# A change to a kernel

A Trainium2 kernel in Tile for eight cores. Each change is traced through the code before it is run; then its result is given, and at the end why.

## The inputs

From the reference program:

~~~python
D_MODEL = 1024
BATCH = 1
SEQ = 1024
DEPTH = 2
N_META = 16
BLOCK = 128
MLA_HEADS = 4
Q_LORA = 256
KV_LORA = 256
QK_NOPE = 128
QK_ROPE = 64
QK_HEAD = QK_NOPE + QK_ROPE
V_HEAD = 128
MLA_WIDTH = MLA_HEADS * V_HEAD
RET_HEADS = 4
RET_HEAD = 128
RET_WIDTH = RET_HEADS * RET_HEAD
MIX_WIDTH = MLA_WIDTH + RET_WIDTH
IN_SIZES = (Q_LORA, KV_LORA, QK_ROPE, RET_WIDTH, RET_WIDTH, RET_WIDTH, RET_WIDTH)
N_IN = sum(IN_SIZES)
D_FF = -(-(8 * D_MODEL) // (3 * 256)) * 256
ROPE_BASE = 10000.0
EPS = 1e-6
NEG_INF = -1e30
kernel_name = "hybrid_mla_retention_swiglu"
_drawn_inputs = setup_float32
def setup_float32(seed: int = 0) -> dict:
    key = jax.random.key(0)
    ks = jax.random.split(key, 20)
    def w(k, shape, fan_in):
        return jax.random.normal(k, shape, jnp.float32) * fan_in ** -0.5
    def gain(k, shape):
        return 1.0 + 0.02 * jax.random.normal(k, shape, jnp.float32)
    return {
        "x": jax.random.normal(ks[0], (BATCH, SEQ, D_MODEL), jnp.float32),
        "meta_tokens": jax.random.normal(ks[1], (N_META, D_MODEL), jnp.float32),
        "attn_norm_g": gain(ks[2], (DEPTH, D_MODEL)),
        "w_in": w(ks[3], (DEPTH, D_MODEL, N_IN), D_MODEL),
        "q_a_norm_g": gain(ks[4], (DEPTH, Q_LORA)),
        "w_q_b": w(ks[5], (DEPTH, Q_LORA, MLA_HEADS * QK_HEAD), Q_LORA),
        "kv_a_norm_g": gain(ks[6], (DEPTH, KV_LORA)),
        "w_kv_b": w(ks[7], (DEPTH, KV_LORA, MLA_HEADS * (QK_NOPE + V_HEAD)), KV_LORA),
        "q_norm_g": gain(ks[8], (DEPTH, QK_HEAD)),
        "k_norm_g": gain(ks[9], (DEPTH, QK_HEAD)),
        "mla_out_norm_g": gain(ks[10], (DEPTH, MLA_WIDTH)),
        "ret_norm_g": gain(ks[11], (DEPTH, RET_WIDTH)),
        "ret_norm_b": 0.02 * jax.random.normal(ks[12], (DEPTH, RET_WIDTH), jnp.float32),
        "w_out": w(ks[13], (DEPTH, MIX_WIDTH, D_MODEL), MIX_WIDTH),
        "ffn_norm_g": gain(ks[14], (DEPTH, D_MODEL)),
        "w_gate_up": w(ks[15], (DEPTH, D_MODEL, 2 * D_FF), D_MODEL),
        "w_down": w(ks[16], (DEPTH, D_FF, D_MODEL), D_FF),
    }
def setup_float32(seed=0):
    import zlib
    import numpy as np
    out = dict(_drawn_inputs(seed))
    spreads = {}
    factors = {'q_a_norm_g': 4.605,
     'q_norm_g': 4.995,
     'k_norm_g': 4.458,
     'mla_out_norm_g': 3.331,
     'ret_norm_g': 6.061,
     'ret_norm_b': 5.621,
     'ffn_norm_g': 3.393}
    for name, (base, spread) in spreads.items():
        noise = np.random.default_rng([zlib.crc32(name.encode()), seed]).standard_normal(out[name].shape)
        drawn = base * np.exp(spread * noise) if base else spread * noise
        out[name] = __import__('jax').numpy.asarray(drawn.astype(out[name].dtype))
    for name, factor in factors.items():
        out[name] = (out[name] * factor).astype(out[name].dtype)
    return out
def setup_inputs():
    return {k: jnp.asarray(v).astype(jnp.bfloat16) for k, v in setup_float32(0).items()}
~~~

## The kernel

This version passes the check below. Parts that the changes do not touch are left out, as marked.

~~~python
import ml_dtypes
import numpy as np
import concourse.bass as bass
import concourse.tile as tile
from concourse import mybir
from concourse.replica_groups import get_hbm_peer
F32 = mybir.dt.float32
BF = mybir.dt.bfloat16
FH = mybir.dt.float16
ACT = mybir.ActivationFunctionType
ALU = mybir.AluOpType
AX = mybir.AxisListType
ALL = ("core_a", "core_b", "hbm")
GROUPS = [list(range(8))]
T = 130
EPS = 1e-6
NEG = -1e30
def input_shard_spec():
    return {"x": (None, ALL, None), "meta_tokens": (ALL, None)}
def host_tables():
    gam = 1.0 - 2.0 ** (-5.0 - np.arange(4, dtype=np.float64))
    lg = np.log(gam)
# ... lines 23 to 30 left out
    def ang(dim, pos):
        inv = (10000.0 ** (-np.arange(0, dim, 2, dtype=np.float32) / np.float32(dim))).astype(np.float32)
        return (pos.astype(np.float32)[:, None] * inv[None, :]).astype(np.float32)
    for c in range(8):
# ... lines 35 to 37 left out
        rope[c, :, 0] = np.tile(np.cos(am).T, (4, 1))
        rope[c, :, 1] = np.tile(np.sin(am).T, (4, 1))
        rope[c, :, 2] = np.tile(np.cos(ar).T, (2, 1))
        rope[c, :, 3] = np.tile(np.sin(ar).T, (2, 1))
# ... lines 42 to 88 left out
def kernel(tc, ins, outs):
    nc = tc.nc
    V, S, G, P, SY = nc.vector, nc.scalar, nc.gpsimd, nc.tensor, nc.sync
# ... lines 92 to 96 left out
    with ExitStack() as st:
        cp = st.enter_context(tc.sbuf_pool(name="cst", bufs=1))
        wp = st.enter_context(tc.sbuf_pool(name="wts", bufs=1))
        ap_ = st.enter_context(tc.sbuf_pool(name="act", bufs=1))
        pp = st.enter_context(tc.psum_pool(name="ps", bufs=1))
        def mm(shape=(128, 512), dt=F32, n=None):
            return pp.tile(list(shape), dt, name="mm", tag="mm", bufs=8)
        SH = {"kh16": ("x16", 2), "rv16": ("x16", 2), "qh16": ("x16", 2), "rk_": ("rn", 1), "rqn": ("rn", 1), "sqn": ("sqn", 1),
              "sqn2": ("sqn", 1), "xt": ("b2k", 2), "mt": ("b2k", 2), "sq": ("b2k", 2), "om": ("b2k", 2), "hT": ("hg", 1), "identf": ("on", 2),
              "sS0": ("aa", 1), "sS1": ("hg", 1)}
        def act(name, shape, dt, bufs=1):
            tag, bufs = SH.get(name, (name, bufs))
            return ap_.tile(list(shape), dt, name=name, tag=tag, bufs=bufs)
        def bc(ap, shape):
            return ap.to_broadcast(list(shape))
        st.enter_context(tc.manual_schedule(engines={mybir.EngineType.PE, mybir.EngineType.Activation, mybir.EngineType.DVE, mybir.EngineType.SP}))
        ones = cp.tile([128, 768], BF, name="ones")
        S.dma_start(out=ones[:], in_=tabs["ones"][:, :])
        xt = act("xt", [128, 1024], BF)
        SY.dma_start(out=xt[:], in_=ins["x"][0])
        dum = cp.tile([128, 512], BF, name="dum")
        V.memset(dum[:], 0.0)
        epsc = cp.tile([128, 2], F32, name="epsc")
        V.memset(epsc[:, 0:1], EPS)
        V.memset(epsc[:, 1:2], 192 * EPS)
        def warm(n):
            pw = mm([128, 512])
            for i in range(n):
                P.matmul(pw[:], dum[:, 0:128], dum[:], start=True, stop=True)
        ga1 = cp.tile([16, 128], BF, name="ga1")
        SY.dma_start(out=ga1[:], in_=ins["attn_norm_g"].rearrange("l (k p) -> (l k) p", p=128))
        mt = act("mt", [2, 1024], BF)
        S.dma_start(out=mt[:], in_=ins["meta_tokens"][:, :])
        S.preload_act_table_set("natural_log_exp_and_others")
        rope = cp.tile([128, 4, T], F32, name="rope")
        G.dma_start(out=rope[:].rearrange("p a t -> p (a t)"), in_=tabs["rope"][bass.ds(pid * 128, 128), :])
        ga2 = cp.tile([12, 256], BF, name="ga2")
        V.memset(ga2[:], 0.0)
        gb = cp.tile([40, 128], BF, name="gb")
        off = {"k_norm_g": 8, "q_norm_g": 10}
        S.dma_start(out=ga2[0:4, 0:128], in_=ins["kv_a_norm_g"].rearrange("l (k p) -> (l k) p", p=128))
        SY.dma_start(out=ga2[8:10, 0:192], in_=ins["k_norm_g"][:, :])
        mats = cp.tile([128, 640], FH, name="mats")
        S.dma_start(out=mats[:], in_=tabs["mats"][:, :])
        pc = cp.tile([128, 172], F32, name="pc")
        G.dma_start(out=pc[:], in_=tabs["percore"][bass.ds(pid * 128, 128), :])
        mask = cp.tile([128, 1024], BF, name="mask")
        G.dma_start(out=mask[:], in_=tabs["mask"][bass.ds(pid * 128, 128), :])
        S.dma_start(out=ga2[4:8, 0:128], in_=ins["q_a_norm_g"].rearrange("l (k p) -> (l k) p", p=128))
        S.dma_start(out=ga2[10:12, 0:192], in_=ins["q_norm_g"][:, :])
        cst = cp.tile([128, 1536], FH, name="cst")
# ... lines 148 to 161 left out
        qrz = cp.tile([128, 4, T], FH, name="qrz")
        V.memset(qrz[:], 0.0)
        pmz2 = cp.tile([128, 2, 128], FH, name="pmz2")
        V.memset(pmz2[:], 0.0)
        qmz = cp.tile([128, 3, 4, 32], FH, name="qmz")
        V.memset(qmz[:], 0.0)
        sz = cp.tile([128, 2, 128], FH, name="sz")
        V.memset(sz[:], 0.0)
        mallv = cp.tile([128, 512], FH, name="mallv")
        G.memset(mallv[:], 0.0)
        diag = cp.tile([128, 32, 128], FH, name="diag")
        def gains(nm, g_, n, w_=1):
            gf = cp.tile([128, w_, n], F32, name=nm + "f")
# ... lines 175 to 182 left out
        h = cp.tile([128, 8, T], F32, name="h")
# ... lines 184 to 190 left out
        V.tensor_copy(out=h[:, 0:4, 0:128], in_=pst[0][:])
        S.copy(h[:, 4:8, 0:128], pst[1][:])
        V.tensor_copy(out=h[:, :, 128:130], in_=psm[:])
        GN = gains("ga1", ga1, 16)
        def ring(name, shape, tag="ring", bufs=7):
            return wp.tile(list(shape), BF, name=name, tag=tag, bufs=bufs)
        queue = []
        def wdma(out, in_, after=None):
            d = SY.dma_start(out=out, in_=in_)
            queue.append(d)
            if after is not None:
                tc.add_manual_dep(d.ins, after.ins.name, mybir.DependencyInfo(mybir.DependencyClass.Sync, mybir.DependencyReason.DATA),
                                  reason="behind the exchange")
            if len(queue) > 3:
                tc.add_manual_dep(d.ins, queue[-4].ins.name, mybir.DependencyInfo(mybir.DependencyClass.Sync, mybir.DependencyReason.DATA),
                                  reason="bounded queue")
        def wload(l):
            w = {"late": [], "later": []}
            win = ins["w_in"][l].rearrange("(k p) n -> p k n", p=128)
            wa = wp.tile([128, 8, 576], BF, name="wa", tag="wa", bufs=1)
            wdma(wa[:, :, 256:576], win[:, :, 256:576])
            wkv = wp.tile([128, 2, 1024], BF, name="wkv", tag="wkv", bufs=1)
            wdma(wkv[:], ins["w_kv_b"][l].rearrange("(k p) n -> p k n", p=128))
            wdma(wa[:, :, 0:256], win[:, :, 0:256])
            wq = wp.tile([128, 2, 768], BF, name="wq", tag="wq", bufs=1)
            w["a"], w["kv"], w["q"] = wa, wkv, wq
            for i, nm in ((1, "rk"), (2, "rv"), (0, "rq"), (3, "rg")):
                t = ring("w" + nm, [128, 8, 512])
                w[nm] = t
                def rload(k, after=None, t=t, i=i):
                    wdma(t[:, k:k + 4], win[:, k:k + 4, 576 + 512 * i:1088 + 512 * i], after)
                if l == 0 and nm != "rk":
                    w["late"] += [lambda after=None, f=rload: f(0, after), lambda after=None, f=rload: f(4, after)]
                    if nm == "rq":
                        w["late"].append(lambda after=None: wdma(cst[:], tabs["cst"][:, :]))
                else:
                    rload(0)
                    rload(4)
                if nm == "rk":
                    wqs = ins["w_q_b"][l].rearrange("(k p) (h d) -> p k h d", p=128, h=4)
                    for k in range(2):
                        wdma(wq[:, k, 0:512].rearrange("p (h d) -> p h d", h=4), wqs[:, k, :, 0:128])
                        wdma(wq[:, k, 512:768].rearrange("p (h d) -> p h d", h=4), wqs[:, k, :, 128:192])
            wo = ins["w_out"][l].rearrange("(k p) n -> p k n", p=128)
            for i in range(2):
                t = ring("wo%d" % i, [128, 4, 1024])
                w["o%d" % i] = t
                kk = 4 * i
                for k in (0, 2):
                    f = lambda after=None, t=t, k=k, kk=kk: wdma(t[:, k:k + 2], wo[:, kk + k:kk + k + 2, :])
                    if l == 0:
                        w["later"].append(f)
                    else:
                        f()
            return w
        def fload(l, w, after):
            tags = {"g5": ("kt", 1), "g6": ("vu", 2), "g7": ("vu", 2), "d4": ("kt", 1)}
            wg = ins["w_gate_up"][l].rearrange("(k p) n -> p k n", p=128)
            if l == 0:
                tags = {"g5": ("kt", 1), "d1": ("vu", 2), "d2": ("vu", 2)}
                for i in range(6):
                    n = 256 if i < 5 else 128
                    t = ring("wg%d" % i, [128, 8, 512], *tags.get("g%d" % i, ("ring", 7)))
                    wdma(t[:, :, 0:n], wg[:, :, bass.ds(half + 256 * i, n)], after if i == 0 else None)
# ... lines 255 to 283 left out
        def powm(o, i, eps):
            S.activation(o, i, ACT.Ln, bias=epsc[:, 0:1] if eps == EPS else epsc[:, 1:2])
            S.activation(o, o, ACT.Exp, scale=-0.5)
        GRP = ((0, 3), (3, 3), (6, 2))
        class Norm:
            def __init__(self, gain, TT):
                self.gain, self.TT = gain, TT
                self.hg = act("hg", [128, 8, T], F32)
                self.sq = act("sq", [128, 8, T], BF)
                self.ps = None
            def feed(self, a, n):
                S.activation(self.sq[:, a:a + n, 0:self.TT], h[:, a:a + n, 0:self.TT], ACT.Square)
            def sums(self, a, n):
                if self.ps is None:
                    self.ps = mm([128, T])
                for k in range(a, a + n):
                    P.matmul(self.ps[:, 0:self.TT], o1024, self.sq[:, k, 0:self.TT], start=k == 0, stop=k == 7)
            def scale(self, a, n, eng):
                eng.tensor_tensor(self.hg[:, a:a + n, 0:self.TT], h[:, a:a + n, 0:self.TT],
                                bc(self.gain[:, a:a + n].unsqueeze(2), [128, n, self.TT]), op=ALU.mult)
            def finish(self):
                TT = self.TT
# ... lines 306 to 314 left out
                return hn
        def lin(ps, w, c0, n, src, t0, t1):
            for k in range(8):
                P.matmul(ps, w[:, k, c0:c0 + n], src[:, k, t0:t1], start=k == 0, stop=k == 7)
# ... lines 319 to 326 left out
        for l in range(2):
            first = l == 0
            TQ = T if first else 128
            hn = na.finish()
            KT = wp.tile([128, 2, 8, 3, T], FH, name="KT", tag="kt", bufs=1)
            VA = wp.tile([128, 8, 512], FH, name="VA", tag="vu", bufs=2)
            UA = wp.tile([128, 8, 528], FH, name="UA", tag="vu", bufs=2)
            ko, qo = off["k_norm_g"], off["q_norm_g"]
            go, bo = off["ret_norm_g"] + 4 * l, off["ret_norm_b"] + 4 * l
            def two(t, j, TT):
                if isinstance(t, list):
                    return t[j][:, :, 0:TT]
                return t[:, j, 0:2 * T].rearrange("p (a t) -> p a t", a=2)[:, :, 0:TT]
            def linear(w_, nm_, TT, js, pb):
                for j in js:
                    for i in range(2):
                        lin(two(pb, j, TT)[:, i], w_[nm_], 256 * j + 128 * i, 128, hn, 0, TT)
# ... lines 344 to 371 left out
            if first:
                V.tensor_copy(out=ga2[:, 192:256], in_=ga2[:, 128:192])
                GA = gains("ga2", ga2, 12, 2)
# ... lines 375 to 419 left out
            def q_sum():
                for j in range(2):
                    psq = mm([128, 2, T])
                    for i in range(2):
                        P.matmul(psq[:, i, 0:TQ], o1, sqn2[:, 2 * j + i, 0:TQ], start=True, stop=False)
                        P.matmul(psq[:, i, 0:TQ], opar[i], sqr[:, j, 0:TQ], start=False, stop=True)
                    powm(rqn[:, 2 * j:2 * j + 2, 0:TQ], psq[:, :, 0:TQ], 192 * EPS)
# ... lines 427 to 474 left out
            with tc.collective(replica_groups=GROUPS, shared_outs=[KT[:], VA[:], mallv[:]], sems=4, stream="kv") as cc:
# ... lines 476 to 482 left out
                for j in range(2):
                    cc.wait_inc(cc.sems[j], inc[j], acquire=[KT[:, j]])
                cc.wait_inc(cc.sems[3], i3, acquire=[mallv[:]])
                cc.wait_inc(cc.sems[2], inc[2], acquire=[VA[:]])
            for i, f in enumerate(w["late"]):
                f(klast if i == 1 else None)
            def rk_lin(j):
                if j or first:
                    while len(prk) <= j:
                        prk.append(mm([128, 2, T]))
                    linear(w, "rk", T, (j,), prk)
            def rk_copy(j):
                S.copy(kh16[:, 2 * j:2 * j + 2, :], two(prk, j, T))
            def rot(src, j, TT):
                pr = mm([128, 2, T])
                for i in range(2):
                    P.matmul(pr[:, i, 0:TT], r128T, src[:, 2 * j + i, 0:TT], start=True, stop=True)
                return pr
# ... lines 501 to 507 left out
            def rv_lin(j):
                pv_ = mm([128, 2, T])
                for i in range(2):
                    lin(pv_[:, i], w["rv"], 256 * j + 128 * i, 128, hn, 0, T)
                S.copy(rv16[:, 2 * j:2 * j + 2, :], pv_[:])
# ... lines 513 to 515 left out
            def u_k():
                pkt = mm([128, 4, 128], FH)
                for i in range(4):
                    P.transpose(pkt[:, i, :], kh[:, i, 0:128], ident)
                V.tensor_tensor(kz[:], pkt[:], bc(zeta.unsqueeze(2), [128, 4, 128]), op=ALU.mult)
# ... lines 521 to 528 left out
            def u_send():
# ... lines 530 to 533 left out
                with tc.collective(replica_groups=GROUPS, shared_outs=[UA[:]], sems=1, stream="u") as cc:
                    i2 = cc.remote_dma_broadcast_einops(UA[:], usend[:], remote_sem=cc.sems[0], repeat="R p f -> S p R f")
                    cc.wait_inc(cc.sems[0], i2, acquire=[UA[:]])
                for i, f in enumerate(w["later"]):
                    f(ucp if i == 0 else None)
# ... lines 539 to 543 left out
            srt = act("srt", [128, 4, 128], FH)
            def rq_lin(j):
                ps = mm([128, 2, T])
                for i in range(2):
                    lin(ps[:, i, 0:TQ], w["rq"], 256 * j + 128 * i, 128, hn, 0, TQ)
                S.copy(qh16[:, 2 * j:2 * j + 2, 0:TQ], ps[:, :, 0:TQ])
            def rq_rot(j):
                pr = rot(qh16, j, TQ)
                t1 = act("t1", [128, 2, T], F32, bufs=2)
                t2 = act("t2", [128, 2, T], F32, bufs=2)
                (V if first else G).tensor_tensor(t1[:, :, 0:TQ], qh16[:, 2 * j:2 * j + 2, 0:TQ], bc(rope[:, 2:3, 0:TQ], [128, 2, TQ]), op=ALU.mult)
                V.tensor_tensor(t2[:, :, 0:TQ], pr[:, :, 0:TQ], bc(rope[:, 3:4, 0:TQ], [128, 2, TQ]), op=ALU.mult)
                V.tensor_tensor(qh[:, 2 * j:2 * j + 2, 0:TQ], t1[:, :, 0:TQ], t2[:, :, 0:TQ], op=ALU.add)
                G.tensor_tensor(qx[:, 2 * j:2 * j + 2], qh[:, 2 * j:2 * j + 2, 0:128], xi.rearrange("p (h t) -> p h t", h=4)[:, 2 * j:2 * j + 2],
                                op=ALU.mult)
            def rg_lin(j):
                ps = mm([128, 2, T])
                for i in range(2):
                    lin(ps[:, i, 0:TQ], w["rg"], 256 * j + 128 * i, 128, hn, 0, TQ)
                return lambda: V.tensor_scalar(sg[:, 2 * j:2 * j + 2, 0:TQ], ps[:, :, 0:TQ], -40.0, None, op0=ALU.max)
            def silu_gate(j):
                th = act("th", [128, 2, T], F32, bufs=2)
                sj = sg[:, 2 * j:2 * j + 2, 0:TQ]
                S.activation(th[:, :, 0:TQ], sj, ACT.Exp, scale=-1.0)
                S.activation(th[:, :, 0:TQ], th[:, :, 0:TQ], ACT.Ln, bias=1.0)
                S.activation(th[:, :, 0:TQ], th[:, :, 0:TQ], ACT.Exp, scale=-1.0)
                G.tensor_tensor(sj, th[:, :, 0:TQ], sj, op=ALU.mult)
                G.tensor_tensor(sgb[:, 2 * j:2 * j + 2, 0:TQ], sj, bc(GB[:, bo + 2 * j:bo + 2 * j + 2].unsqueeze(2), [128, 2, TQ]), op=ALU.mult)
                G.tensor_tensor(sj, sj, bc(GB[:, go + 2 * j:go + 2 * j + 2].unsqueeze(2), [128, 2, TQ]), op=ALU.mult)
            def inner():
                psr = mm([128, 4, 128])
                for i in range(4):
                    P.matmul(psr[:, i, :], kh[:, i, 0:128], qh[:, i, 0:128], start=True, stop=True)
                V.tensor_tensor(srt[:], psr[:], dec.rearrange("p (h t) -> p h t", h=4), op=ALU.mult)
# ... lines 578 to 585 left out
            hd = {}
            def metascores(j):
                psm_ = mm([128, 2, 16])
                for i in range(2):
                    hh = 2 * j + i
                    P.matmul(psm_[:, i, :], qn[:, hh, 0:128], KT[:, j, :, i, 128:130], start=True, stop=False)
                    P.matmul(psm_[:, i, :], qrz[:, hh, 0:128], KT[:, j, :, 2, 128:130], start=False, stop=True)
                V.tensor_reduce(mx[:, 2 * j:2 * j + 2], psm_[:], axis=AX.X, op=ALU.max)
                S.copy(smm[:, 2 * j:2 * j + 2], psm_[:])
            def scores(hh):
                mh = act("mh", [128, 2], F32, bufs=2)
                sS = act("sS%d" % (hh % 2), [128, 1024], F32)
                for a in range(2):
                    pS = mm([128, 512])
                    P.matmul(pS[:], qn[:, hh, 0:128], KT[:, hh // 2, 4 * a:4 * a + 4, hh % 2, 0:128], start=True, stop=False)
                    P.matmul(pS[:], qrz[:, hh, 0:128], KT[:, hh // 2, 4 * a:4 * a + 4, 2, 0:128], start=False, stop=True)
                    V.tensor_tensor_reduce(out=sS[:, 512 * a:512 * a + 512], in0=pS[:], in1=mask[:, 512 * a:512 * a + 512], scale=1.0,
                                           scalar=mx[:, hh:hh + 1], op0=ALU.add, op1=ALU.max, accum_out=mh[:, a:a + 1])
                V.tensor_scalar(nb[:, hh:hh + 1], mh[:, 1:2], mh[:, 0:1], -sc, op0=ALU.max, op1=ALU.mult)
                hd["S", hh] = sS
            def probs(hh):
                pr_ = act("pr_", [128, 1024], FH, bufs=2)
                S.activation(pr_[:], hd["S", hh][:], ACT.Exp, bias=nb[:, hh:hh + 1], scale=sc, accum_out=ssum[:, hh:hh + 1])
                S.activation(pmz2[:, hh % 2, 0:16], smm[:, hh, :], ACT.Exp, bias=nb[:, hh:hh + 1], scale=sc, accum_out=ssum[:, 4 + hh:5 + hh])
                s_ = ssum[:, hh:hh + 1]
                hd["P", hh] = pr_
            def turn(hh):
                pT = mm([128, 8, 128], FH)
                for i in range(8):
                    P.transpose(pT[:, i, :], hd["P", hh][:, 128 * i:128 * i + 128], ident)
                pX = mm([128, 128], FH)
                P.transpose(pX[:], pmz2[:, hh % 2, :], ident)
                pt = act("pt", [128, 8, 128], FH, bufs=2)
                V.tensor_copy(out=pt[:], in_=pT[:])
                ptm = act("ptm", [128, 128], FH, bufs=2)
                V.tensor_copy(out=ptm[:], in_=pX[:])
                hd["T", hh] = (pt, ptm)
            def values(hh):
                pt, ptm = hd["T", hh]
                hd["O", hh] = mm([128, 128])
                po = hd["O", hh][:]
                P.matmul(po, ptm[:], mallv[:, 128 * hh:128 * hh + 128], start=True, stop=False)
                for i in range(8):
                    P.matmul(po, pt[:, i, :], VA[:, i, 128 * hh:128 * hh + 128], start=False, stop=i == 7)
            def rms_rows(po_, l2, ss, nm):
# ... lines 631 to 636 left out
                return o
            def on_a(hh):
                s_ = ssum[:, hh:hh + 1]
                V.tensor_tensor(s_, s_, ssum[:, 4 + hh:5 + hh], op=ALU.add)
                V.tensor_scalar(oss[:, 4 + hh:5 + hh], s_, s_, EPS, op0=ALU.mult, op1=ALU.mult)
                hd["N", hh] = rms_rows(hd["O", hh][:], oss[:, 4 + hh:5 + hh], oss[:, hh:hh + 1], "on")
            def yout(hh):
                pY = mm([128, 128], FH)
                P.transpose(pY[:], hd["N", hh][:], ident)
                S.activation(y[:, hh, 0:128], pY[:], ACT.Copy, scale=GB[:, mo + hh:mo + hh + 1])
            def stack(src, nm, n=128):
                ps = mm([128, 128])
                for hh in range(4):
                    P.matmul(ps[:], reph[0:n, 128 * hh:128 * hh + 128], src[0:n, 128 * hh:128 * hh + 128], start=hh == 0, stop=hh == 3)
                b = act(nm, [128, 128], FH)
                V.tensor_copy(out=b[:], in_=ps[:])
                return b
            def gnorm(po_, nh, nm):
                st_ = act("gst", [128, 4, 6], F32, bufs=2)
                mv = act("gmv", [128, 4, 2], F32, bufs=2)
                for i in range(nh):
                    V.bn_stats(st_[:, i, :], po_[:, i, :])
                for i in range(nh):
                    V.bn_aggr(mv[:, i, :], st_[:, i, :])
                powm(mv[:, 0:nh, 1], mv[:, 0:nh, 1], EPS)
                def done():
                    V.scalar_tensor_tensor(mv[:, 0:nh, 0], mv[:, 0:nh, 0], -1.0, mv[:, 0:nh, 1], op0=ALU.mult, op1=ALU.mult)
                    o = act(nm, [128, 4, 128], FH)
                    for i in range(nh):
                        if i % 2 == 0:
                            V.tensor_scalar(o[:, i, :], po_[:, i, :], mv[:, i, 1:2], mv[:, i, 0:1], op0=ALU.mult, op1=ALU.add)
                        else:
                            S.activation(o[:, i, :], po_[:, i, :], ACT.Identity, scale=mv[:, i, 1:2], bias=mv[:, i, 0:1])
                    return o
                return done
            def metatok():
                um = act("um", [128, 2, 4, 16], FH)
                for i in range(2):
                    V.tensor_copy(out=um[:, i].rearrange("p h (r t) -> p h r t", r=8),
                                  in_=UA[:, :, 512 + 8 * i:520 + 8 * i].rearrange("p r (h t) -> p h r t", h=4))
                hd["um"] = um
                pmt = mm([16, 8, 128], FH)
                for i in range(8):
                    P.transpose(pmt[:, i, :], um[:, i // 4, i % 4, :], ident)
                kvm = act("kvm", [16, 8, 128], FH)
                V.tensor_copy(out=kvm[:], in_=pmt[:])
                hd["kvm"] = kvm
            def metastate():
                kvm = hd["kvm"]
                pu0 = mm([128, 4, 128])
                for i in range(4):
                    P.matmul(pu0[:, i, :], kvm[:, i, :], kvm[:, 4 + i, :], start=True, stop=True)
                u0 = act("u0", [128, 4, 128], FH)
                S.copy(u0[:], pu0[:])
                return u0
            def state_a(i0, i1):
                if i0 == 0:
                    hd["st"] = mm([128, 4, 128])
                for i in range(i0, i1):
                    for c in range(7):
                        P.matmul(hd["st"][:, i, :], diag[:, 4 * c + 4 + i, :], UA[:, c, 128 * i:128 * i + 128], start=i == 0 and c == 0, stop=False)
            def state_b(u0):
                for i in range(4):
                    P.matmul(hd["st"][:, i, :], diag[:, i, :], u0[:, i, :], start=False, stop=i == 3)
                sst = act("sst", [128, 4, 128], FH)
                S.copy(sst[:, 0:2], hd["st"][:, 0:2])
                V.tensor_copy(out=sst[:, 2:4], in_=hd["st"][:, 2:4])
                return sst
            def cross(sst):
                por = mm([128, 4, 128])
                for i in range(4):
                    P.matmul(por[:, i, :], srt[:, i, :], rv[:, i, :], start=True, stop=False)
                    P.matmul(por[:, i, :], qx[:, i, :], sst[:, i, :], start=False, stop=True)
                return gnorm(por, 4, "orn")
            def yret(orn):
                prT = mm([128, 4, 128], FH)
                for i in range(4):
                    P.transpose(prT[:, i, :], orn[:, i, :], ident)
                tt = act("tt", [128, 4, 128], F32)
                V.tensor_tensor(tt[:], prT[:], sg[:, :, 0:128], op=ALU.mult)
                V.tensor_tensor(y[:, 4:8, 0:128], tt[:], sgb[:, :, 0:128], op=ALU.add)
            def mq_scores():
                for i, src in enumerate((qn, qrz)):
                    G.tensor_copy(out=qmz[:, i, :, 0:2], in_=src[:, :, 128:130])
                qm = [qmz[:, i].rearrange("p h i -> p (h i)") for i in range(2)]
                pm_ = mm([128, 4, 16])
                for hh in range(4):
                    P.matmul(pm_[:, hh, :], qm[0], KT[:, hh // 2, :, hh % 2, 128:130], start=True, stop=False)
                    P.matmul(pm_[:, hh, :], qm[1], KT[:, hh // 2, :, 2, 128:130], start=False, stop=True)
                smq = act("smq", [128, 64], F32)
                mq = act("mq", [128, 2], F32)
                V.tensor_tensor(smq[:], pm_[:].rearrange("p h k -> p (h k)"), mmask, op=ALU.add)
                V.tensor_reduce(mq[:, 0:1], smq[:], axis=AX.X, op=ALU.max)
                V.tensor_scalar(mq[:, 1:2], mq[:, 0:1], -sc, None, op0=ALU.mult)
                sume = act("sume", [128, 3], F32)
                S.activation(sz[:, 0, 0:64], smq[:], ACT.Exp, bias=mq[:, 1:2], scale=sc, accum_out=sume[:, 0:1])
                V.tensor_scalar(sume[:, 1:2], sume[:, 0:1], sume[:, 0:1], EPS, op0=ALU.mult, op1=ALU.mult)
                hd["sume"] = sume
            def mq_mla():
                vst = stack(mallv, "vst")
                pzt = mm([128, 128], FH)
                P.transpose(pzt[:], sz[:, 0, :], ident)
                szt = act("szt", [128, 128], FH, bufs=2)
                V.tensor_copy(out=szt[:], in_=pzt[:])
                pom = mm([128, 128])
                P.matmul(pom[:], szt[:], vst[:], start=True, stop=True)
                sume = hd["sume"]
                hd["onm"] = rms_rows(pom[:], sume[:, 1:2], sume[:, 2:3], "onm")
            def mq_mla_y():
                pmT = mm([128, 128], FH)
                P.transpose(pmT[:], hd["onm"][:], ident)
                v0 = pmT[:].rearrange("p (h i) -> p h i", h=4)
                V.tensor_tensor(y[:, 0:4, 128:130], v0[:, :, 0:2], bc(GB[:, mo:mo + 4].unsqueeze(2), [128, 4, 2]), op=ALU.mult)
            def mq_ret():
                G.tensor_copy(out=qmz[:, 2, :, 0:2], in_=qh[:, :, 128:130])
                prm = mm([128, 64])
                P.matmul(prm[:], qmz[:, 2].rearrange("p h i -> p (h i)"), hd["um"][:, 0].rearrange("p h k -> p (h k)"), start=True, stop=True)
                V.tensor_tensor(sz[:, 1, 0:64], prm[:], mdec, op=ALU.mult)
                rst = stack(hd["kvm"][:, 4:8].rearrange("p a f -> p (a f)"), "rst", 16)
                pzt = mm([128, 128], FH)
                P.transpose(pzt[:], sz[:, 1, :], ident)
                szt = act("szt", [128, 128], FH, bufs=2)
                V.tensor_copy(out=szt[:], in_=pzt[:])
                pom = mm([128, 1, 128])
                P.matmul(pom[:, 0, :], szt[:], rst[:], start=True, stop=True)
                return gnorm(pom, 1, "orm")
            def mq_ret_y(orm):
                pmT = mm([128, 128], FH)
                P.transpose(pmT[:], orm[:, 0, :], ident)
                v1 = pmT[:].rearrange("p (h i) -> p h i", h=4)
                tm = act("tm", [128, 4, 2], F32)
                V.tensor_tensor(tm[:], v1[:, :, 0:2], sg[:, :, 128:130], op=ALU.mult)
                V.tensor_tensor(y[:, 4:8, 128:130], tm[:], sgb[:, :, 128:130], op=ALU.add)
            def acc3():
                return [mm([128, 3, T]) for g in range(3)]
            pg3 = []
            def wout(ks, gs=(0, 1, 2)):
                if not pg3:
                    pg3.extend(acc3())
                for g in gs:
                    o0, n = GRP[g]
                    for k in ks:
                        for i in range(n):
                            oc = o0 + i
                            wt = w["o%d" % (k // 4)][:, k % 4]
                            P.matmul(pg3[g][:, i, 0:TQ], wt[:, 128 * oc:128 * oc + 128], y[:, k, 0:TQ], start=k == 0 and i == 0,
                                     stop=k == 7 and i == n - 1)
            if first:
                q_sum()
                rk_lin(0)
                q_norm(0, qt)
                rk_copy(0)
                rk_lin(1)
# ... lines 790 to 793 left out
                GB = gains("gb", gb, 40)
                warm(4)
            else:
                q_lin()
# ... lines 798 to 809 left out
                u_v()
                rq_lin(0)
                u_send()
                rq_lin(1)
                rq_rot(0)
                rq_rot(1)
                rg_lin(0)()
                silu_gate(0)
            metascores(0)
            scores(0)
            scores(1)
            probs(0)
            if not first:
                g1 = rg_lin(1)
            metascores(1)
            scores(2)
            probs(1)
            if first:
                u_k()
                rv_lin(0)
                turn(0)
                rv_lin(1)
                scores(3)
                u_v()
                values(0)
                probs(2)
                u_send()
                turn(1)
                probs(3)
                on_a(0)
                turn(2)
                values(1)
                on_a(1)
                rq_lin(0)
                mq_scores()
                turn(3)
                values(2)
                on_a(2)
                rq_lin(1)
                yout(0)
                mq_mla()
                rq_rot(0)
                values(3)
                rg_lin(0)()
                on_a(3)
                rq_rot(1)
                rg_lin(1)()
                silu_gate(0)
                yout(1)
                yout(2)
                inner()
                silu_gate(1)
                warm(2)
                metatok()
                state_a(0, 2)
                u0 = metastate()
                state_a(2, 4)
                mq_mla_y()
                sst = state_b(u0)
                yout(3)
            else:
                turn(0)
                scores(3)
                values(0)
                probs(2)
                turn(1)
                probs(3)
                on_a(0)
                turn(2)
                values(1)
                on_a(1)
                g1()
                metatok()
                turn(3)
                silu_gate(1)
                values(2)
                on_a(2)
                inner()
                state_a(0, 2)
                u0 = metastate()
                yout(0)
                state_a(2, 4)
                values(3)
                yout(1)
                sst = state_b(u0)
                on_a(3)
                yout(2)
            gn = cross(sst)
            if first:
                gm = mq_ret()
            wout((0, 1))
            if not first:
                yout(3)
            orn = gn()
            if first:
                orm = gm()
            wout((2, 3))
            yret(orn)
            if first:
                mq_ret_y(orm)
            warm(3)
            nf = Norm(GB[:, off["ffn_norm_g"] + 8 * l:off["ffn_norm_g"] + 8 * l + 8], TQ)
            warm(2)
            for g, (o0, n) in enumerate(GRP):
                wout((4, 5, 6, 7), (g,))
                V.tensor_tensor(h[:, o0:o0 + n, 0:TQ], h[:, o0:o0 + n, 0:TQ], pg3[g][:, 0:n, 0:TQ], op=ALU.add)
                nf.feed(o0, n)
                if g < 2:
                    nf.scale(o0, n, (G, V)[g])
            warm(3)
            for o0, n in GRP:
                nf.sums(o0, n)
            hf = nf.finish()
            aa = act("aa", [128, 22, T], BF)
            def gate_up(src, i, c0, n):
                pg = mm([128, 2, T])
                pu_ = mm([128, 2, T])
                for j in range(n):
                    lin(pg[:, j, 0:TQ], w["g%d" % i], 128 * j, 128, src, 0, TQ)
                for j in range(n):
                    lin(pu_[:, j, 0:TQ], w["g%d" % i], 256 + 128 * j, 128, src, 0, TQ)
                th = act("th", [128, 2, T], F32, bufs=2)
                tanh = S.activation(th[:, 0:n, 0:TQ], pg[:, 0:n, 0:TQ], ACT.Tanh, scale=0.5)
                tg = act("tg", [128, 2, T], F32, bufs=2)
                V.scalar_tensor_tensor(tg[:, 0:n, 0:TQ], th[:, 0:n, 0:TQ], 1.0, pg[:, 0:n, 0:TQ], op0=ALU.add, op1=ALU.mult)
                V.tensor_tensor(aa[:, c0:c0 + n, 0:TQ], pu_[:, 0:n, 0:TQ], tg[:, 0:n, 0:TQ], op=ALU.mult)
                return tanh
            if not first:
                for i in range(11):
                    gate_up(hf, i, 2 * i, 2)
                break
            def to_peer(pairs, stream):
                with tc.collective(replica_groups=GROUPS, shared_outs=[o for o, i_ in pairs], sems=len(pairs), stream=stream) as cc:
                    for arm in tc.SwitchCoreId([mybir.EngineType.Pool], n=128):
                        to = get_hbm_peer(arm.pa)
                        for q, (o, i_) in enumerate(pairs):
                            cc.remote_dma(o, i_, remote_sem=cc.sems[q], pid=to.peer_pid, routing_id=to.peer_routing_id,
                                          dma_engine_mask=to.peer_dma_mask)
                    for q, (o, i_) in enumerate(pairs):
                        cc.wait_inc(cc.sems[q], 16, acquire=[o])
            hfp = act("hfp", [128, 8, T], FH)
            yrecv = act("yrecv", [128, 8, T], FH)
            to_peer([(hfp[:], hf[:])], "p")
            for src, c0 in ((hf, 0), (hfp, 11)):
                for i in range(3):
                    gate_up(src, i, c0 + 2 * i, 2)
            for i in range(3, 6):
                for src, c0 in ((hfp, 11), (hf, 0)):
                    last_tanh = gate_up(src, i, c0 + 2 * i, 2 if i < 5 else 1)
            pre = S.preload_act_table_set("natural_log_exp_and_others")
            tc.add_manual_dep(pre.ins, last_tanh.ins.name, mybir.DependencyInfo(mybir.DependencyClass.NoSync, mybir.DependencyReason.DATA),
                              reason="table order")
            w2 = wload(1)
            def down(acc, g, c0):
                o0, n = GRP[g]
                for k in range(11):
                    for i in range(n):
                        P.matmul(acc[g][:, i, :], w["d%d" % (k // 4)][:, k % 4, 128 * (o0 + i):128 * (o0 + i) + 128], aa[:, c0 + k, :],
                                 start=k == 0 and i == 0, stop=k == 10 and i == n - 1)
            ysend = act("y", [128, 8, T], FH)
            pgp = acc3()
            for g, (o0, n) in enumerate(GRP):
                down(pgp, g, 11)
                V.tensor_scalar(ysend[:, o0:o0 + n, :], pgp[g][:, 0:n, :], 0.5, None, op0=ALU.mult)
            to_peer([(yrecv[:, o0:o0 + n, :], ysend[:, o0:o0 + n, :]) for o0, n in GRP], "q")
            na = Norm(GN[:, 8:16], T)
# ... lines 976 to 987 left out
            w = w2
        identf = act("identf", [128, 128], F32)
        V.tensor_copy(out=identf[:], in_=identb)
        hT = act("hT", [128, 1024], F32)
        for a in range(2):
            pf = mm([128, 4, 128])
            for k in range(4):
                P.transpose(pf[:, k, :], h[:, 4 * a + k, 0:128], identf[:])
            S.copy(hT[:, 512 * a:512 * a + 512], pf[:].rearrange("p a f -> p (a f)"))
        ev = [wp.tile([128, 2, 8, 256], BF, name="ev0", tag="wa", bufs=1), wp.tile([128, 2, 8, 256], BF, name="ev1", tag="vu", bufs=2)]
        om = act("om", [128, 4, 256], BF)
        pieces = [(0, 0, 256), (1, 0, 256), (2, 0, 256), (3, 0, 128), (3, 128, 128)]
        for q, c0, n in pieces:
            pd = mm([128, n])
            for k in range(22):
                a = 22 * q + k
                P.matmul(pd[:], aa[:, k, 0:128], w["d%d" % (a // 16)][:, a % 16, c0:c0 + n], start=k == 0, stop=k == 21)
            V.scalar_tensor_tensor(om[:, q, c0:c0 + n], pd[:], 0.5, hT[:, 256 * q + c0:256 * q + c0 + n], op0=ALU.mult, op1=ALU.add)
        evf = [ev[q // 2][:, q % 2].rearrange("p r f -> p (r f)")[:, 8 * c0:8 * c0 + 8 * n].rearrange("p (r f) -> p r f", r=8) for q, c0, n in pieces]
        with tc.collective(replica_groups=GROUPS, shared_outs=evf, sems=5, stream="o") as cc:
            inc = [cc.remote_dma_broadcast_einops(evf[i], om[:, q, c0:c0 + n], remote_sem=cc.sems[i], repeat="R p f -> S p R f")
                   for i, (q, c0, n) in enumerate(pieces)]
            for i in range(5):
                cc.wait_inc(cc.sems[i], inc[i], acquire=[evf[i]])
        for i, (q, c0, n) in enumerate(pieces):
            SY.dma_start(out=out[0].rearrange("(r p) f -> p r f", p=128)[:, :, 256 * q + c0:256 * q + c0 + n], in_=evf[i])
~~~

## The check

Each version is built for the chip and then run in the instruction-level simulator with its race detector on. The run must end, and the outputs must be finite and agree with the reference within bounds. A version can fail by a data race, a semaphore race, a deadlock, NaN or inf, wrong values, a read of memory that it has not written, or a refusal by the build. The simulator fills memory that was never written with NaN and refuses most reads of bytes that still belong to an earlier tile. Tile gives a tile its slot at its first write; tiles of one tag take their slots in the order in which the code first writes them, while other ready work may be reordered; a deadlock over slots is found when the kernel is built.

## Change 1, to the kernel above

~~~diff
--- before.py
+++ after.py
@@ -109,7 +109,7 @@
             return ap_.tile(list(shape), dt, name=name, tag=tag, bufs=bufs)
         def bc(ap, shape):
             return ap.to_broadcast(list(shape))
-        st.enter_context(tc.manual_schedule(engines={mybir.EngineType.PE, mybir.EngineType.Activation, mybir.EngineType.DVE, mybir.EngineType.SP}))
+        st.enter_context(tc.manual_schedule(engines={mybir.EngineType.PE, mybir.EngineType.Activation, mybir.EngineType.DVE, mybir.EngineType.SP, mybir.EngineType.Pool}))
         ones = cp.tile([128, 768], BF, name="ones")
         S.dma_start(out=ones[:], in_=tabs["ones"][:, :])
         xt = act("xt", [128, 1024], BF)
@@ -237,7 +237,7 @@
                 w["o%d" % i] = t
                 kk = 4 * i
                 for k in (0, 2):
-                    f = lambda after=None, t=t, k=k, kk=kk: wdma(t[:, k:k + 2], wo[:, kk + k:kk + k + 2, :])
+                    f = lambda after=None, t=t, k=k, kk=kk: wdma(t[:, k:k + 2], wo[:, kk + k:kk + k + 2, :], after)
                     if l == 0:
                         w["later"].append(f)
                     else:
@@ -672,12 +672,16 @@
             def metatok():
                 um = act("um", [128, 2, 4, 16], FH)
                 for i in range(2):
-                    V.tensor_copy(out=um[:, i].rearrange("p h (r t) -> p h r t", r=8),
+                    G.tensor_copy(out=um[:, i].rearrange("p h (r t) -> p h r t", r=8),
                                   in_=UA[:, :, 512 + 8 * i:520 + 8 * i].rearrange("p r (h t) -> p h r t", h=4))
                 hd["um"] = um
+            def metaturn():
+                um = hd["um"]
                 pmt = mm([16, 8, 128], FH)
                 for i in range(8):
                     P.transpose(pmt[:, i, :], um[:, i // 4, i % 4, :], ident)
+                return pmt
+            def metacopy(pmt):
                 kvm = act("kvm", [16, 8, 128], FH)
                 V.tensor_copy(out=kvm[:], in_=pmt[:])
                 hd["kvm"] = kvm
@@ -710,9 +714,9 @@
                 return gnorm(por, 4, "orn")
             def yret(orn):
                 prT = mm([128, 4, 128], FH)
+                tt = act("tt", [128, 4, 128], F32)
                 for i in range(4):
                     P.transpose(prT[:, i, :], orn[:, i, :], ident)
-                tt = act("tt", [128, 4, 128], F32)
                 V.tensor_tensor(tt[:], prT[:], sg[:, :, 0:128], op=ALU.mult)
                 V.tensor_tensor(y[:, 4:8, 0:128], tt[:], sgb[:, :, 0:128], op=ALU.add)
             def mq_scores():
@@ -738,6 +742,9 @@
                 P.transpose(pzt[:], sz[:, 0, :], ident)
                 szt = act("szt", [128, 128], FH, bufs=2)
                 V.tensor_copy(out=szt[:], in_=pzt[:])
+                hd["mq"] = szt, vst
+            def mq_mla_o():
+                szt, vst = hd["mq"]
                 pom = mm([128, 128])
                 P.matmul(pom[:], szt[:], vst[:], start=True, stop=True)
                 sume = hd["sume"]
@@ -752,13 +759,16 @@
                 prm = mm([128, 64])
                 P.matmul(prm[:], qmz[:, 2].rearrange("p h i -> p (h i)"), hd["um"][:, 0].rearrange("p h k -> p (h k)"), start=True, stop=True)
                 V.tensor_tensor(sz[:, 1, 0:64], prm[:], mdec, op=ALU.mult)
-                rst = stack(hd["kvm"][:, 4:8].rearrange("p a f -> p (a f)"), "rst", 16)
+                hd["rst"] = stack(hd["kvm"][:, 4:8].rearrange("p a f -> p (a f)"), "rst", 16)
+            def mq_ret_t():
                 pzt = mm([128, 128], FH)
                 P.transpose(pzt[:], sz[:, 1, :], ident)
                 szt = act("szt", [128, 128], FH, bufs=2)
                 V.tensor_copy(out=szt[:], in_=pzt[:])
+                hd["mr"] = szt
+            def mq_ret_o():
                 pom = mm([128, 1, 128])
-                P.matmul(pom[:, 0, :], szt[:], rst[:], start=True, stop=True)
+                P.matmul(pom[:, 0, :], hd["mr"][:], hd["rst"][:], start=True, stop=True)
                 return gnorm(pom, 1, "orm")
             def mq_ret_y(orm):
                 pmT = mm([128, 128], FH)
@@ -770,6 +780,7 @@
             def acc3():
                 return [mm([128, 3, T]) for g in range(3)]
             pg3 = []
+            ko = (0, 1, 2, 3, 4, 5, 6, 7)
             def wout(ks, gs=(0, 1, 2)):
                 if not pg3:
                     pg3.extend(acc3())
@@ -779,8 +790,8 @@
                         for i in range(n):
                             oc = o0 + i
                             wt = w["o%d" % (k // 4)][:, k % 4]
-                            P.matmul(pg3[g][:, i, 0:TQ], wt[:, 128 * oc:128 * oc + 128], y[:, k, 0:TQ], start=k == 0 and i == 0,
-                                     stop=k == 7 and i == n - 1)
+                            P.matmul(pg3[g][:, i, 0:TQ], wt[:, 128 * oc:128 * oc + 128], y[:, k, 0:TQ], start=k == ko[0] and i == 0,
+                                     stop=k == ko[-1] and i == n - 1)
             if first:
                 q_sum()
                 rk_lin(0)
@@ -819,12 +830,10 @@
             scores(0)
             scores(1)
             probs(0)
-            if not first:
-                g1 = rg_lin(1)
-            metascores(1)
-            scores(2)
-            probs(1)
             if first:
+                metascores(1)
+                scores(2)
+                probs(1)
                 u_k()
                 rv_lin(0)
                 turn(0)
@@ -837,76 +846,89 @@
                 turn(1)
                 probs(3)
                 on_a(0)
+                rq_lin(0)
                 turn(2)
                 values(1)
                 on_a(1)
-                rq_lin(0)
-                mq_scores()
+                rq_lin(1)
+                rq_rot(0)
                 turn(3)
                 values(2)
                 on_a(2)
-                rq_lin(1)
+                g0 = rg_lin(0)
+                rq_rot(1)
+                mq_scores()
+                g0()
+                values(3)
+                on_a(3)
+                silu_gate(0)
+                metatok()
+                g1 = rg_lin(1)
+                pmt = metaturn()
+                inner()
+                mq_mla()
+                metacopy(pmt)
                 yout(0)
-                mq_mla()
-                rq_rot(0)
-                values(3)
-                rg_lin(0)()
-                on_a(3)
-                rq_rot(1)
-                rg_lin(1)()
-                silu_gate(0)
+                u0 = metastate()
+                g1()
+                state_a(0, 4)
+                silu_gate(1)
+                mq_mla_o()
                 yout(1)
+                sst = state_b(u0)
+                mq_ret()
                 yout(2)
-                inner()
-                silu_gate(1)
-                warm(2)
+                gn = cross(sst)
+                mq_mla_y()
+                mq_ret_t()
+                yout(3)
+                wout((0, 1))
+                gm = mq_ret_o()
+                wout((2,))
+                orn = gn()
+                orm = gm()
+                wout((3,))
+                yret(orn)
+                mq_ret_y(orm)
+            else:
+                g1 = rg_lin(1)
+                metascores(1)
                 metatok()
-                state_a(0, 2)
-                u0 = metastate()
-                state_a(2, 4)
-                mq_mla_y()
-                sst = state_b(u0)
-                yout(3)
-            else:
+                scores(2)
+                probs(1)
+                pmt = metaturn()
                 turn(0)
                 scores(3)
+                metacopy(pmt)
                 values(0)
+                u0 = metastate()
                 probs(2)
                 turn(1)
+                inner()
+                state_a(0, 4)
                 probs(3)
+                sst = state_b(u0)
                 on_a(0)
                 turn(2)
                 values(1)
+                g1()
+                gn = cross(sst)
                 on_a(1)
-                g1()
-                metatok()
+                silu_gate(1)
                 turn(3)
-                silu_gate(1)
                 values(2)
                 on_a(2)
-                inner()
-                state_a(0, 2)
-                u0 = metastate()
+                orn = gn()
                 yout(0)
-                state_a(2, 4)
                 values(3)
                 yout(1)
-                sst = state_b(u0)
+                wout((0,))
                 on_a(3)
+                yret(orn)
+                wout((1,))
                 yout(2)
-            gn = cross(sst)
-            if first:
-                gm = mq_ret()
-            wout((0, 1))
-            if not first:
                 yout(3)
-            orn = gn()
-            if first:
-                orm = gm()
-            wout((2, 3))
-            yret(orn)
-            if first:
-                mq_ret_y(orm)
+                wout((2, 3))
             warm(3)
             nf = Norm(GB[:, off["ffn_norm_g"] + 8 * l:off["ffn_norm_g"] + 8 * l + 8], TQ)
             warm(2)
@@ -929,11 +951,10 @@
                 for j in range(n):
                     lin(pu_[:, j, 0:TQ], w["g%d" % i], 256 + 128 * j, 128, src, 0, TQ)
                 th = act("th", [128, 2, T], F32, bufs=2)
-                tanh = S.activation(th[:, 0:n, 0:TQ], pg[:, 0:n, 0:TQ], ACT.Tanh, scale=0.5)
+                S.activation(th[:, 0:n, 0:TQ], pg[:, 0:n, 0:TQ], ACT.Tanh, scale=0.5)
                 tg = act("tg", [128, 2, T], F32, bufs=2)
                 V.scalar_tensor_tensor(tg[:, 0:n, 0:TQ], th[:, 0:n, 0:TQ], 1.0, pg[:, 0:n, 0:TQ], op0=ALU.add, op1=ALU.mult)
                 V.tensor_tensor(aa[:, c0:c0 + n, 0:TQ], pu_[:, 0:n, 0:TQ], tg[:, 0:n, 0:TQ], op=ALU.mult)
-                return tanh
             if not first:
                 for i in range(11):
                     gate_up(hf, i, 2 * i, 2)
@@ -955,10 +976,8 @@
                     gate_up(src, i, c0 + 2 * i, 2)
             for i in range(3, 6):
                 for src, c0 in ((hfp, 11), (hf, 0)):
-                    last_tanh = gate_up(src, i, c0 + 2 * i, 2 if i < 5 else 1)
-            pre = S.preload_act_table_set("natural_log_exp_and_others")
-            tc.add_manual_dep(pre.ins, last_tanh.ins.name, mybir.DependencyInfo(mybir.DependencyClass.NoSync, mybir.DependencyReason.DATA),
-                              reason="table order")
+                    gate_up(src, i, c0 + 2 * i, 2 if i < 5 else 1)
+            S.preload_act_table_set("natural_log_exp_and_others")
             w2 = wload(1)
             def down(acc, g, c0):
                 o0, n = GRP[g]
@@ -996,7 +1015,7 @@
             S.copy(hT[:, 512 * a:512 * a + 512], pf[:].rearrange("p a f -> p (a f)"))
         ev = [wp.tile([128, 2, 8, 256], BF, name="ev0", tag="wa", bufs=1), wp.tile([128, 2, 8, 256], BF, name="ev1", tag="vu", bufs=2)]
         om = act("om", [128, 4, 256], BF)
-        pieces = [(0, 0, 256), (1, 0, 256), (2, 0, 256), (3, 0, 128), (3, 128, 128)]
+        pieces = [(q, 0, 256) for q in range(4)]
         for q, c0, n in pieces:
             pd = mm([128, n])
             for k in range(22):
@@ -1004,10 +1023,10 @@
                 P.matmul(pd[:], aa[:, k, 0:128], w["d%d" % (a // 16)][:, a % 16, c0:c0 + n], start=k == 0, stop=k == 21)
             V.scalar_tensor_tensor(om[:, q, c0:c0 + n], pd[:], 0.5, hT[:, 256 * q + c0:256 * q + c0 + n], op0=ALU.mult, op1=ALU.add)
         evf = [ev[q // 2][:, q % 2].rearrange("p r f -> p (r f)")[:, 8 * c0:8 * c0 + 8 * n].rearrange("p (r f) -> p r f", r=8) for q, c0, n in pieces]
-        with tc.collective(replica_groups=GROUPS, shared_outs=evf, sems=5, stream="o") as cc:
+        with tc.collective(replica_groups=GROUPS, shared_outs=evf, sems=4, stream="o") as cc:
             inc = [cc.remote_dma_broadcast_einops(evf[i], om[:, q, c0:c0 + n], remote_sem=cc.sems[i], repeat="R p f -> S p R f")
                    for i, (q, c0, n) in enumerate(pieces)]
-            for i in range(5):
+            for i in range(4):
                 cc.wait_inc(cc.sems[i], inc[i], acquire=[evf[i]])
         for i, (q, c0, n) in enumerate(pieces):
             SY.dma_start(out=out[0].rearrange("(r p) f -> p r f", p=128)[:, :, 256 * q + c0:256 * q + c0 + n], in_=evf[i])
~~~

### Trace

1. Hunks in order.
 - `manual_schedule` gains `EngineType.Pool`, so GpSimd also runs in code order.
 - The `wo` lambda passes `after` on; the first layer-0 `wo` load then waits on `ucp`.
 - `metatok` copies `um` on GpSimd and is split into `metaturn` (PSUM `pmt`) and `metacopy` (`kvm`).
 - `tt` is declared earlier in `yret`.
 - `mq_mla_o` is split off `mq_mla`; `mq_ret_t` and `mq_ret_o` are split off `mq_ret`, passing through `hd["mq"]`, `hd["mr"]`, `hd["rst"]`.
 - `ko` is rebound to a tuple and gives `start`/`stop` in `wout`.
 - Both layers' call sequences are reordered (tags "mm", "on", "szt").
 - The `last_tanh` dependency is dropped.
 - `pieces` goes from five to four, and `sems` from 5 to 4.

2. Pool order. Does Pool block on an exchange whose send comes later? In `u_send` the line `cc.remote_dma_broadcast_einops(UA[:], ...)` precedes `cc.wait_inc(cc.sems[0], i2, ...)`, and the stream "kv" waits likewise follow the sends. Each core sends first, so no circle among cores appears in the printed lines. The bodies of `u_send` lines 530 to 533 are left out.

3. `after` on `wo`. `f(ucp if i == 0 else None)` now adds a Sync edge from SP to `ucp`. `ucp` is created in unseen lines of `u_send`. The weights that produce `usend` are issued earlier on SP, so the edge points backwards as far as is printed.

4. `um` on GpSimd: source `UA` and destination `um` are both SBUF, both fp16. GpSimd is barred from PSUM, and neither operand of this copy lies there. `mq_ret`'s own GpSimd copy and the PE reads of `um` are dependencies tracked by the tile history. `metatok` runs after `u_send` in both layers, so `UA` is written first.

5. `ko`. Top of the loop: `ko, qo = off["k_norm_g"], off["q_norm_g"]`, so 8 and 10. The new tuple is bound after the "kv" collective is written. Could a later closure still want the number? Among the visible later calls is `q_norm`, whose body is left out; key normalisation must precede the "kv" send. At l = 1 the loop top rebinds 8. Nothing printed breaks.

 `wout`: first k = 0, i = 0 gives `start`; k = 7, i = n - 1 gives `stop`. Layer 0 runs (0,1), (2,), (3,), then (4..7); layer 1 runs (0,), (1,), (2,3), then (4..7). Every k occurs once, with 0 first and 7 last.

6. PSUM "mm", 8 slots. Layer 0: `g0` holds one until `g0()`; later `g1` and `pmt` hold two while `inner` and `mq_mla` use short ones. From `cross`, `por` is one, `wout((0, 1))` adds three, `mq_ret_o` adds one: five held, plus a transient. Layer 1 holds `g1`, `pmt`, or `O` with `por`, then three of `pg3`: at most about six. The count fits eight.

7. SBUF slots of "on". `on_a` stores `hd["N", hh] = rms_rows(..., "on")`, and the tile is last read by `P.transpose(pY[:], hd["N", hh][:], ident)` in `yout(hh)`. How many slots has the tag? The body of `rms_rows` is left out, but `SH` says `"identf": ("on", 2)`. The other shared tags match the counts their tiles use (`"hT": ("hg", 1)` beside `hg` with default 1; `"sS0": ("aa", 1)` beside `aa`). The printed figure is therefore 2 slots.

 Old layer 0: N0, N1, then N2 needs `yout(0)`. After `values(2)` PE had only `rq_lin(1)`, the `mq_mla` work whose inputs came from the earlier `mq_scores`, and `yout(0)`. The transpose of `mq_scores` already preceded `on_a(2)`. In that order `mq_mla` came after `yout(0)`, so PE reached `yout(0)` without the stalled engine.

 New layer 0: `on_a(0)`, `on_a(1)`, `on_a(2)`, then `rg_lin(0)`, `rq_rot(1)`, `mq_scores`, `g0()`, `values(3)`, `on_a(3)`, `silu_gate(0)`, `metatok`, `rg_lin(1)`, `metaturn`, `inner`, `mq_mla`, `metacopy`, and only then `yout(0)`. With two slots, N2's first write waits for `yout(0)`.

8. Can PE reach `yout(0)` with N2 unwritten? The engine that writes N2 is unseen, so each is tried.
 - VectorE: it stops in `on_a(2)`. `rq_rot(1)`'s `qh` add is later on VectorE. GpSimd's `qx` product waits for `qh`, and GpSimd, now in order, cannot reach `G.tensor_copy(out=qmz[...])` of `mq_scores`. PE's `P.matmul(pm_...)` reads `qmz` and stops, before `yout(0)`.
 - ScalarE: it stops before `silu_gate(0)`'s `Exp` into `th`. GpSimd's `G.tensor_tensor(sj, th...)` stops, then `metatok` behind it, so PE stops at `metaturn`'s transpose of `um`.
 - GpSimd: it stops itself, and `qmz` is not written.
 Each case closes a circle: N2 → `yout(0)` → PE → GpSimd → the stalled engine. `on_a(3)` would need `yout(1)` and repeats it.

9. Layer 1 for comparison: `on_a(2)`, `gn()`, `yout(0)`, `values(3)`, `yout(1)`, then `on_a(3)`. After `values(2)` PE goes directly to `yout(0)`, so two slots suffice there. Only layer 0 breaks the spacing.

10. Remaining places. `szt` has two slots and two uses in layer 0. `kvm` is written by `metacopy` before `metastate` and `mq_ret`. `hd["mq"]`, `hd["mr"]` and `hd["rst"]` are set before they are read. The dropped table dependency is covered by ScalarE's manual order. Final pieces: q = 0..3, n = 256, `evf` [128, 8, 256], four semaphores for four sends, and `pd` of 1024 bytes fits a bank.

11. Weighing: the one fault found is the slot circle of "on" in layer 0. It holds on every schedule as the four engines run in code order, provided the tag has the two slots that `SH` gives; the hidden `rms_rows` line is the only doubt. The builder's slot assignment would meet it first, before any value is computed. The forecast is a deadlock.

Verdict before the run: it deadlocks (chance of passing: 17 in 100).

### Result

The version deadlocked.

~~~text
concourse.bass_interp.DeadlockException: Deadlock detected!
Tile on_851 (needed by I-852, InstActivation from kernel.py::636) is waiting for a slot of tag 'on' (without tag= or offset=, a tile's tag is its name) of pool 'act' (bufs=2); all of that tag's slots are held by on_740, on_791.
Tile wd0_707 (needed by I-708, InstDMACopy from kernel.py::199) is waiting for a slot of tag 'ring' of pool 'wts' (bufs=7); all of that tag's slots are held by wg0_689, wg1_692, wg2_695, wg3_698, wg4_701, wo0_216, wo1_217.
If the tiles on a line above must be live at the same time, raise bufs= for their tag or give some of them another tag.
Core 0, ins I-709, InstDMACopy from kernel.py::199 deadlocked waiting for instruction I-708, InstDMACopy from kernel.py::199 to start in instruction I-709
Core 0, ins I-711, InstDMACopy from kernel.py::199 deadlocked waiting for instruction I-709, InstDMACopy from kernel.py::199 to start in instruction I-711
Core 0, ins I-896, InstActivation from kernel.py::736 deadlocked waiting for instruction I-852, InstActivation from concourse/ker
~~~

## Why change 1 failed

Another version passed the same check. Against the failing version:

~~~diff
--- before.py
+++ after.py
@@ -102,7 +102,7 @@
         def mm(shape=(128, 512), dt=F32, n=None):
             return pp.tile(list(shape), dt, name="mm", tag="mm", bufs=8)
         SH = {"kh16": ("x16", 2), "rv16": ("x16", 2), "qh16": ("x16", 2), "rk_": ("rn", 1), "rqn": ("rn", 1), "sqn": ("sqn", 1),
-              "sqn2": ("sqn", 1), "xt": ("b2k", 2), "mt": ("b2k", 2), "sq": ("b2k", 2), "om": ("b2k", 2), "hT": ("hg", 1), "identf": ("on", 2),
+              "sqn2": ("sqn", 1), "xt": ("b2k", 2), "mt": ("b2k", 2), "sq": ("b2k", 2), "om": ("b2k", 2), "hT": ("hg", 1), "identf": ("tt", 1), "onm": ("onm", 1), "on": ("on", 4),
               "sS0": ("aa", 1), "sS1": ("hg", 1)}
         def act(name, shape, dt, bufs=1):
             tag, bufs = SH.get(name, (name, bufs))
~~~

The rule comes from the message and from the opening's account of Tile: a tile whose tag has no free slot waits until one is released. The message prints bufs=2 for "on"; `SH` itself names that tag only for `identf`, also with 2. `on_740` and `on_791` hold both, and they are likely the normalised rows of heads 0 and 1. `on_851`, likely head 2's from `on_a(2)`, is needed by I-852, an `InstActivation`, so ScalarE stops there.

The slot is released after `yout(0)` transposes head 0. In the changed layer 0, PE meets `metaturn()` and `mq_mla()` before `yout(0)`. `mq_mla` transposes `sz`, and ScalarE's later `Exp` in `mq_scores` writes it. I-896, reported as waiting on I-852, is likely that `Exp`. `metaturn` needs `um`, whose GpSimd copy queues behind `silu_gate(0)`'s products, and those need ScalarE's `th`. So I-852 waits on `yout(0)`, and `yout(0)` waits on work behind I-852.

The first kernel had the same 2 slots. There PE went from `values(2)` through `rq_lin(1)` to `yout(0)`, with no input from behind `on_a(2)`.

The waiting `wd0_707` is likely a consequence: `wo0_216` and `wo1_217` still hold two of the 7 ring slots.

The repair's `"on": ("on", 4)` gives each of the four heads a slot. That cures the circle. Moving `identf` to `tt` takes the final identity off the tag.

On a chip. The build stops while the instructions are being ordered, so no program exists and nothing reaches a chip.

The trace in hindsight. The forecast was right, and by the right cause. Steps 7 and 8 decided it. The result settles step 8's three cases: the stalled writer is an Activation, so the ScalarE branch is the one that happened.

Step 7 is false in "PE had only `rq_lin(1)`, the `mq_mla` work" before `yout(0)`. In the old order `yout(0)` precedes `mq_mla()`, as its later sentence says. It is also false in "The transpose of `mq_scores` already preceded `on_a(2)`": `mq_scores` has no transpose. That transpose of `sz` is in `mq_mla`, after `on_a(2)`.

The doubt in step 7 about the hidden slot count closes: the message prints bufs=2. Steps 2, 3 and 5 rested partly on left-out lines, and step 8 on the unseen `rms_rows`. No second fault was named.

To carry over. When a change reorders calls under in-order engines, count how many tiles of each tag are live before the first one's last reader. Then check that everything ahead of that reader on its engine can finish without work queued behind the tile that waits for a slot.
